# A change to a kernel

A Trainium2 kernel in raw Bass. Each change is traced through the code before it is run; then its result is given, and at the end why.

## The inputs

From the reference program:

~~~python
D_MODEL = 1024
BATCH = 1
SEQ = 256
DEPTH = 2
HEAD_DIM = 64
ROPE_THETA = 500000.0
ROPE_FRAC = 4
EPS = 1e-6
Q_BLOCK = 128
A_WIDTH = D_MODEL // 2
A_GROUPS = 4
A_GDIM = A_WIDTH // A_GROUPS
A_CHUNK = 128
B_HEADS = 8
B_QK_DIM = 32
B_V_DIM = 2 * B_QK_DIM
B_WIDTH = B_HEADS * B_V_DIM
C_WIDTH = D_MODEL // 2
C_KERNEL = 31
D_HEADS = 8
D_KV_GROUPS = 2
D_WIDTH = D_HEADS * HEAD_DIM
CMP_BLOCK = 32
CMP_STRIDE = 16
CMP_HIDDEN = 2 * HEAD_DIM
SLC_BLOCK = 64
SLC_TOPK = 16
WINDOW = 512
MEM_TOKENS = 256
M_HEADS = 4
M_WIDTH = M_HEADS * HEAD_DIM
MIX_WIDTH = A_WIDTH + B_WIDTH + M_WIDTH
EVEN_SPLITS = (A_WIDTH, A_WIDTH, A_WIDTH,
               2 * B_HEADS * B_QK_DIM, 2 * B_HEADS * B_QK_DIM, B_WIDTH, B_WIDTH,
               M_WIDTH, M_WIDTH)
ODD_SPLITS = (C_WIDTH, C_WIDTH, C_WIDTH,
              D_WIDTH, 6 * D_KV_GROUPS * HEAD_DIM, 3 * D_HEADS, D_WIDTH,
              M_WIDTH, M_WIDTH)
EVEN_IN = sum(EVEN_SPLITS)
ODD_IN = sum(ODD_SPLITS)
D_RNN = D_MODEL
def setup_inputs(seed=0):
    out = dict(first_inputs(seed))
    for name, value in second_inputs(seed + 1).items():
        if name != "x":
            out[name + "_2"] = value
    return out
def setup_inputs(seed=0):
    import zlib
    import numpy as np
    out = dict(_drawn_inputs(seed))
    spreads = {}
    factors = {'mem_norm': 7.841,
     'l0_a_vnorm': 4.243,
     'l0_b_qnorm': 2.963,
     'l0_b_knorm': 2.703,
     'l0_b_lk1': 2.986,
     'l0_b_lq2': 8.0,
     'l0_b_subln': 3.196,
     'l0_m_qnorm': 8.0,
     'l0_m_knorm': 8.0,
     'l1_c_conv_b': 3.689,
     'l1_c_norm': 3.106,
     'l1_d_qnorm': 7.143,
     'l1_d_knorm': 7.319,
     'l1_d_cmp_pos_k': 8.0,
     'l1_d_cmp_pos_v': 8.0,
     'l1_m_qnorm': 8.0,
     'l1_m_knorm': 8.0,
     'norm_mix_g_2': 2.896,
     'norm_ffn_g_2': 3.319,
     'lru_ba_2': 8.0,
     'lru_bx_2': 5.959,
     'kv_ada_b_2': 6.417,
     'kv_norm_g_2': 8.0,
     'mla_kv_latent_g_2': 8.0,
     'mla_q_latent_g_2': 8.0,
     'final_g_2': 2.812}
    for name, (base, spread) in spreads.items():
        noise = np.random.default_rng([zlib.crc32(name.encode()), seed]).standard_normal(out[name].shape)
        drawn = base * np.exp(spread * noise) if base else spread * noise
        out[name] = __import__('jax').numpy.asarray(drawn.astype(out[name].dtype))
    for name, factor in factors.items():
        out[name] = (out[name] * factor).astype(out[name].dtype)
    return out
~~~

## The kernel

This version passes the check below. Parts that the changes do not touch are left out, as marked.

~~~python
import math
from contextlib import ExitStack
import numpy as np
import concourse.bass as bass
from concourse import mybir
F32 = mybir.dt.float32
F32R = mybir.dt.float32r
I32 = mybir.dt.int32
U32 = mybir.dt.uint32
ALU = mybir.AluOpType
ACT = mybir.ActivationFunctionType
AX = mybir.AxisListType
P = 128
S = 256
NT = S // P
D = 1024
KD = D // P
# ... lines 18 to 66 left out
    def __call__(self, ins, sem=None, wait=True):
        sem = self.own if sem is None else sem
# ... lines 69 to 74 left out
def build(nc, I, out, upto=99):
    ctx = ExitStack()
    counts = {}
    lasting = lambda name: ctx.enter_context(nc.semaphore(name))
    of_stage, cleared = [], []
    def sem(name):
        of_stage.append(nc.alloc_semaphore(name))
        return of_stage[-1]
# ... lines 83 to 98 left out
    def place(name, shape, dt=F32, size=None):
        n = size or int(np.prod(shape[1:])) * 4
        t = nc.alloc_sbuf_tensor_at(name, list(shape), dt, offset=at[0])
# ... lines 102 to 109 left out
    iota = place("iota_row", [P, P])
    stats = place("stats", [P, 64])
    CS = place("silu_c", [P, KD])
    X = place("x_res", [P, NT, D])
# ... lines 114 to 117 left out
    GROW = place("gate_row", [P, D])
    TMP = place("gated", [P, 512])
    RINGS = at[0] = AUX + 4 * KD * S * 2
    HT = place("h_t", [P, KD, S])
    slot_e1 = place("slot_e1", [P, S])
    slot_e2 = place("slot_e2", [P, S])
    slot_g = place("slot_gate", [P, S])
# ... lines 125 to 135 left out
    assert WORK_END <= TOP, (WORK_END, TOP)
    slots = [nc.alloc_sbuf_tensor_at(f"panel{i}", [P, SLOT // 4], F32, offset=o)
             for i, o in enumerate((PANELS, PANELS + SLOT, WORK_END - SLOT))]
    MOD_RING = WORK_END - SLOT - 16384
    mod_ring = nc.alloc_sbuf_tensor_at("mod_ring", [P, 3, D], F32, offset=MOD_RING)
    CROW = nc.alloc_sbuf_tensor_at("silu_c_row", [P, D], F32, offset=MOD_RING + 12288)
    class Zone:
        def __init__(self):
            self.at, self.n, self.limit = WORK, 0, MOD_RING
        def __call__(self, name, shape, dt=F32):
            self.n += 1
            t = nc.alloc_sbuf_tensor_at(f"{name}_{self.n}", list(shape), dt, offset=self.at)
            self.at += (int(np.prod(shape[1:])) * 4 + 31) // 32 * 32
            assert self.at <= self.limit, (name, self.at, self.limit)
# ... lines 150 to 152 left out
    banks = [bank_pair[:, i, :] for i in range(2)] + [nc.alloc_psum_tensor(f"bank{i}", [P, 512], F32) for i in range(2, 8)]
# ... lines 154 to 173 left out
    pn["even_out"] = wide(I["l0_w_out"], KMIX, D)
# ... lines 175 to 183 left out
    pn["odd_out"] = wide(I["l1_w_out"], KMIX, D)
    lru_panels = lambda n0, groups: panel([rows_by_k(I["lru_w_in_2"][0], KD, n0, 512)], groups)
    pn["lru_rec"] = [lru_panels(D + 512 * i, 2) for i in range(2)]
# ... lines 187 to 191 left out
    pn["lru_out"] = wide(I["lru_w_out_2"][0], KD, D)
    pn["peer_q0"] = wide(I["peer_w_q_2"][0], KD, 2 * D)
# ... lines 194 to 201 left out
    pn["ukv"] = [panel([stacked(I["mla_w_uk_2"], 2, 0, D), stacked(I["mla_w_uv_2"], 2, 2, D)], 8)]
    pn["uq"] = [panel([rows_by_k(I["mla_w_uq_2"][0], 3, 0, MLA_HEADS * QK)], 6)]
    pn["mla_out"] = wide(I["mla_w_o_2"][0], KD, D)
    pn["peer_q1"] = wide(I["peer_w_q_2"][1], KD, 2 * D)
# ... lines 206 to 233 left out
    load_early = []
    def issue_early(sp):
        load_small(sp, load_early)
        load_early.clear()
    def bcast(vec):
        return vec.partition_broadcast(P)
    def keep_streaming(bank, n):
        for _ in range(n):
            nc.tensor.matmul(bank[:, 0:NVT * P], ident[:, :], COLS[:, :], start=True, stop=True, skip_group_check=True)
    class Stage:
        count = 0
    def stage():
        Stage.count += 1
        return Stage.count <= upto
    mod_tiles = [w[n0:n0 + P, :] for w, total in ((I["ada_w_2"][0], 6 * D), (I["ada_w_2"][1], 6 * D), (I["kv_ada_w_2"], 2 * D))
                 for n0 in range(0, total, P)]
# ... lines 250 to 256 stand in the diff
        def load(self, sp, steps):
            while self.loads < min((self.steps_planned + steps) // 2 + 3, self.total // 2):
                q = self.loads
                if q >= 3:
                    sp.wait_ge(mod_used, q - 2)
                sp.dma_start(mod_ring[:, q % 3, :], mod_tiles[q]).then_inc(mod_loaded[q % 3], 16)
                self.loads += 1
            self.steps_planned += steps
        def add(self, f, dve, steps):
            for _ in range(min(steps, self.total - self.steps)):
                q = self.steps // 2
                if self.steps % 2:
                    dve.wait_ge(mod_loaded[q % 3], 16 * (q // 3) + 16)
                    w = mod_ring[:, q % 3, :]
                    f(nc.vector.scalar_tensor_tensor(w, w, 1.0, CROW[:, :], ALU.mult, ALU.mult,
                                                     accum_out=MOD[:, q:q + 1]), mod_used)
                self.steps += 1
    modulation = Modulation()
    def project(name, lhs, evac, owner, K=KD, width=None, chunks=None, ahead=3, mod_steps=0,
# ... lines 276 to 287 left out
        plan = mod_steps if type(mod_steps) is list else [mod_steps] * len(todo)
        before = lambda j: m0 + sum(plan[:max(j, 0)])
# ... lines 290 to 622 left out
    def inverse_root(f, v, y, t, mean_done, root_done, eng, done=None):
# ... lines 624 to 628 left out
    def normed(xn, width=D):
# ... lines 630 to 681 left out
    def rows_at(offset):
        return nc.alloc_sbuf_tensor_at(f"normed_rows{Stage.count}", [P, NT, D], F32, offset=offset)
# ... lines 684 to 696 left out
    def transpose_all(pieces, loads=()):
# ... lines 698 to 703 left out
        with StageBlock() as block:
# ... lines 705 to 717 left out
            def body(eng, who, get):
                f = get.on(eng)
                for i, (dst, src) in enumerate(pieces):
# ... lines 721 to 724 left out
                    parts = dst if type(dst) is list else [(dst, 0, c)]
# ... lines 726 to 737 left out
    def group_norms(f, eng, ss, todo, mean_done, root_done, sq):
# ... lines 739 to 743 left out
        done = []
        for i in range(len(todo) + 2):
            if i < len(todo):
                src, _, _, d = todo[i]
                G = src.shape[1]
                assert G * d <= D // 2
                o = (i % 2) * (D // 2)
# ... lines 751 to 791 left out
    def ropes(f, eng, todo, half, tmp):
        before = None
        room = tmp.shape[1] // 2
        used = [0, 0]
        for i in range(len(todo) + 1):
            now = None
            if i < len(todo):
                x, cos, sin = todo[i]
                p, G, _ = x.shape
                assert 4 * G * half <= room
# ... lines 802 to 817 left out
    def attention(steps, score_banks=(0, 1, 6, 7), beside=None):
# ... lines 819 to 837 left out
        slot = lambda s, x: HT[:, (2 * s + x) % 8, :]
        with StageBlock() as block:
# ... lines 840 to 901 left out
            def _(dve):
# ... lines 903 to 905 left out
                def score(s, x):
# ... lines 907 to 912 left out
                    mask = w["mask"][x] if type(w["mask"]) is list else w["mask"]
# ... lines 914 to 1004 left out
    def pool_constants(f, pool, ident_ready):
# ... lines 1006 to 1014 left out
        f(nc.gpsimd.iota(iota[:, :], pattern=[[1, P]], base=0, channel_multiplier=0,
# ... lines 1016 to 1023 left out
    sq = nc.alloc_sbuf_tensor_at("squares_rows", [P, D], F32, offset=WORK + 18048)
    def first_block():
        if not stage():
            return
        memx = zone("mem_rows", [P, NT, D])
        xn = zone("normed", [P, NT, D])
# ... lines 1030 to 1048 left out
        with StageBlock() as block:
# ... lines 1050 to 1106 left out
            def _(act):
# ... lines 1108 to 1125 left out
                def copy(who, k):
# ... lines 1127 to 1130 left out
                    f(nc.scalar.activation(HT[:, k, :], banks[4 + k % 4][:, 0:S], ACT.Copy, scale=gain[:, k:k + 1]),
# ... lines 1132 to 1144 left out
                for q in range(2 * KD):
# ... lines 1146 to 1148 left out
                    if i == 0:
                        act.wait_ge(of_mem["copied_act" if k % 2 else "copied_dve"], k // 2 + 1)
                        nc.scalar.activation(HTH[:, k, :], HT[:, k, :], ACT.Copy).then_inc(src_high, 1)
# ... lines 1152 to 1168 left out
            def _(dve):
                f = dve_f.on(dve)
                v = nc.vector
                def mean(who):
# ... lines 1173 to 1179 left out
                    f(v.tensor_scalar(stats[:, c:c + NT], stats[:, c:c + NT], 1.0 / D, EPS, ALU.mult, ALU.add), done["mean"])
# ... lines 1181 to 1187 left out
                def copy(who, k):
# ... lines 1189 to 1193 left out
                    f(v.tensor_scalar(HT[:, k, :], banks[4 + k % 4][:, 0:S], gain[:, k:k + 1], None, ALU.mult),
# ... lines 1195 to 1205 left out
                for q in range(2 * KD):
# ... lines 1207 to 1209 left out
                    if i == 0:
                        dve.wait_ge(src_high, k + 1)
                        nc.vector.tensor_tensor(HTL[:, k, :], HT[:, k, :], HTH[:, k, :].bitcast(F32), ALU.subtract)\
# ... lines 1213 to 1272 left out
        def evac(f, who, i, t, bank, free, x_done=None):
# ... lines 1274 to 1307 left out
    def even_input():
# ... lines 1309 to 1326 left out
        room = HT[:, :, :].rearrange("p k s -> p (k s)")
# ... lines 1328 to 1453 left out
        with StageBlock() as block:
# ... lines 1455 to 1462 left out
            def _(dve):
# ... lines 1464 to 1467 left out
                for q, (i, k) in enumerate(slices):
                    if i == 0:
                        dve.wait_ge(src_high, k + 1)
                        nc.vector.tensor_tensor(HTL[:, k, :], HT[:, k, :], HTH[:, k, :].bitcast(F32), ALU.subtract)\
# ... lines 1472 to 1482 left out
                    while debt > 0:
# ... lines 1484 to 1494 left out
                        if type(got) is str:
# ... lines 1496 to 1499 left out
                for got in work:
                    if type(got) is str and got not in at:
# ... lines 1502 to 1506 left out
            def _(pe):
# ... lines 1508 to 1542 left out
                for q, (i, k) in enumerate(slices):
# ... lines 1544 to 1548 left out
                    if q == 0:
                        wait_panel(pe, ps[0])
                        for t in range(NT):
                            last = nc.tensor.matmul(acc_bank(g0 + t)[:, :], HT[:, 0, t * P:(t + 1) * P], slots[ps[0] % 3][:, 0:512],
# ... lines 1553 to 1571 left out
            def _(act):
# ... lines 1573 to 1623 left out
                for q, (i, k) in enumerate(slices):
# ... lines 1625 to 1639 left out
                    if i == 0:
                        nc.scalar.activation(HTH[:, k, :], HT[:, k, :], ACT.Copy).then_inc(src_high, 1)
# ... lines 1642 to 1743 left out
    def conv_tile(name, shape):
        nonlocal conv_room
        t = nc.alloc_sbuf_tensor_at(name, shape, F32, offset=conv_room)
        conv_room += int(np.prod(shape[1:])) * 4
        assert conv_room <= RINGS
# ... lines 1749 to 1775 left out
    def odd_input():
# ... lines 1777 to 1793 left out
        turned_act, turned_dve, _, turn_ahead, turn_behind = turned_rows(odd_rows, [(HT, C("l1_norm", 0, 8), None)])
# ... lines 1795 to 1798 left out
        with StageBlock() as block:
# ... lines 1800 to 1807 left out
            def _(pe):
# ... lines 1809 to 1879 left out
                for i, p in enumerate(ps):
# ... lines 1881 to 1883 left out
                    for t in range(NT):
                        j = 2 * i + t
                        wait_acc_free(pe, group(j))
                        for k in range(KD):
                            if j == 0:
                                turn_ahead(pe, k)
                            last = nc.tensor.matmul(acc_bank(group(j))[:, 0:n], HT[:, k, t * P:(t + 1) * P], w[:, k, :],
# ... lines 1891 to 2290 left out
    def lru_block():
# ... lines 2292 to 2300 left out
        assert gout == g0 + len(order)
# ... lines 2302 to 2310 left out
        turned_act, turned_dve, _, turn_ahead, turn_behind = turned_rows(lru_rows, [(HT, GM[:, 0, :], sh1)])
        with StageBlock() as block:
# ... lines 2313 to 2329 left out
            def _(pe):
                def wide_group(g, w, cols):
                    wait_acc_free(pe, g)
                    for h in range(2):
                        for k in range(KD):
                            if g == g0 and h == 0:
                                turn_ahead(pe, k)
                            last = nc.tensor.matmul(acc_bank(g)[:, h * S:(h + 1) * S],
                                                    w[:, k, cols + h * P:cols + h * P + P], HT[:, k, :],
# ... lines 2339 to 2532 left out
    def peer(l, q_name, rows_in, jobs_in, gate_cols, normed_at=None, gains=None):
# ... lines 2534 to 2540 left out
        IDX = zone("key_index", [P, H, 2, NT, TOPK], U32)
        IDF = zone("key_index_f", [P, H, 2, NT, TOPK])
        FULL = 4
        NC = FULL * TOPK + (TOPK - FULL) * (TOPK // FULL)
        CDF = zone("cand_decode_f", [P, 2, 2, NT * TOPK])
        CAND = zone("candidates", [P, 2, NT, NC])
        CV = zone("cand_values", [P, H, NT, TOPK])
        CI = zone("cand_index", [P, H, NT, TOPK], U32)
        CII = CI[:, :, :, :].bitcast(I32)
        CD = zone("cand_decode", [P, H, 4, NT * TOPK], I32)
        C12F = zone("cand_pair_f", [P, H, 2, NT * TOPK])
        EQ = zone("pick", [P, H, 2 * NT * TOPK, TOPK])
        EN = zone("expert_keys", [P, 3, NT, SLOTS])
        SUM = zone("gate_sums", [P, NT * H])
        UE = zone("early_u", [P, 3, D])
        UT_AT = RINGS + 36864
        ACTED = nc.alloc_sbuf_tensor_at(f"early_acted{l}", [P, EARLY, S], F32, offset=UT_AT)
# ... lines 2558 to 2564 stand in the diff
        v_high, v_low = lasting(f"peer{l}_v_high"), lasting(f"peer{l}_v_low")
        if stage():
            ps = pn[q_name]
            g0 = first_group[ps[0]]
            owners.extend("a" for _ in range(H))
            keys_loaded = small[0] + 16
            scored, sc_ready, keys_done, decode_in, decoded, exp_in, exp_out, high = (
                sem(f"peer{l}_{x}") for x in ("scored", "scores_copied", "keys_done", "pairs",
                                              "decoded", "shifted", "exped", "h_high"))
            early_loaded = [sem(f"peer{l}_early_u_loaded{i}") for i in range(3)]
            keys_copied = sem(f"peer{l}_keys_copied")
            turned_act, turned_dve, turned_there, turn_ahead, turn_behind = turned_rows(rows_in, jobs_in)
            early_acted, early_copied = sem(f"peer{l}_early_acted"), sem(f"peer{l}_early_copied")
            ranked, ranks_turned = sem(f"peer{l}_ranked"), sem(f"peer{l}_ranks_turned")
            HEAD_FIRST = 4
            with StageBlock() as block:
                @block.sync
                def _(sp):
# ... lines 2583 to 2585 left out
                    for n in range(ROUTED):
                        if n >= 3:
                            sp.wait_ge(early_acted, n - 2)
                        sp.dma_start(UE[:, n % 3, :], I["peer_u_2"][l][n * P:(n + 1) * P, :]).then_inc(early_loaded[n % 3], 16)
                @block.tensor
                def _(pe):
# ... lines 2592 to 2604 left out
                    for h in range(H):
# ... lines 2606 to 2608 left out
                        for half in range(2):
                            for k in range(KD):
                                if h == 0 and half == 0:
                                    turn_ahead(pe, k)
                                last = nc.tensor.matmul(acc_bank(g0 + h)[:, half * S:(half + 1) * S],
                                                        panel_block(slots[p % 3], h, half, k), HT[:, k, :],
# ... lines 2615 to 2621 left out
                    for n in range(ROUTED):
                        pe.wait_ge(early_loaded[n % 3], 16 * (n // 3) + 16)
                        if n == ROUTED - 1:
# ... lines 2625 to 2627 left out
                        for k in range(KD):
                            last = nc.tensor.matmul(banks[6 + n % 2][:, 0:S], UE[:, n % 3, k * P:(k + 1) * P], HT[:, k, :],
# ... lines 2630 to 2636 left out
                    pe.wait_ge(early_copied, ROUTED - 2)
                    head_products(0, HEAD_FIRST)
                @block.scalar
                def _(act):
                    f = act_f.on(act)
                    def copy_early(n):
                        act.wait_ge(early_acted, n + 1)
                        nc.scalar.activation(ACTED[:, n, :], banks[6 + n % 2][:, 0:S], ACT.Copy).then_inc(early_copied, 1)
# ... lines 2645 to 2651 left out
                    nc.scalar.activation(HTH[:, :, :], HT[:, :, :], ACT.Copy).then_inc(high, 1)
# ... lines 2653 to 2666 left out
                    for n in range(ROUTED - 2):
# ... lines 2668 to 2675 left out
                    copy_early(ROUTED - 2)
                    for i, slot in enumerate((slot_e1, slot_e2)):
# ... lines 2678 to 2689 left out
                def _(dve):
# ... lines 2691 to 2695 left out
                    f(v.tensor_tensor(HTL[:, :, :], HT[:, :, :], HTH[:, :, :].bitcast(F32), ALU.subtract), wait=False)
# ... lines 2697 to 2703 left out
                    for h in range(H + 2):
# ... lines 2705 to 2778 left out
                        if pairs:
                            dve.wait_ge(dve_order, done["pairs"])
                            n = 2 * NT * TOPK
                            v.tensor_tensor(EQ[:, e, :, :], C12F[:, e, :, :].rearrange("p i s -> p (i s)").unsqueeze(2)
                                            .broadcast_to([P, n, TOPK]),
                                            iota[:, 0:TOPK].unsqueeze(1).broadcast_to([P, n, TOPK]),
# ... lines 2785 to 2813 left out
                        sum_up(h)
                    gw = EN[:, 2, :, :].rearrange("p t (h k) -> p (t h) k", h=H)
                    dve.wait_ge(exp_out, 1)
                    f(v.tensor_reduce(SUM[:, :], gw, AX.X, ALU.add))
                    f(v.reciprocal(SUM[:, :], SUM[:, :]))
                    f(v.tensor_tensor(gw, gw, SUM[:, :].unsqueeze(2).broadcast_to([P, th, TOPK]), ALU.mult))
        NB = N_KEYS
        o = RINGS
        def ring(name, shape, dt=F32):
            nonlocal o
            t = nc.alloc_sbuf_tensor_at(f"{name}{l}", [P] + shape, dt, offset=o)
            o += int(np.prod(shape)) * 4
            assert o <= WORK
            return t
        VR, UR, AA = ring("v_ring", [2, D]), ring("u_ring", [2, D]), ring("activated", [2, S])
        WH, WL = ring("weighted_high", [S], F32R), ring("weighted_low", [S], F32R)
        VP = ring("v_parts", [2, 2, D], F32R)
# ... lines 2831 to 2840 stand in the diff
        CRAW = nc.alloc_sbuf_tensor_at(f"c_row{l}", [P, D], F32, offset=WORK + 3 * 4 * D)
# ... lines 2842 to 2848 stand in the diff
            plain, gated = sem(f"peer{l}_plain_onehots"), sem(f"peer{l}_gated")
            pool_hot, rows_copied = sem(f"peer{l}_pool_onehots"), sem(f"peer{l}_rows_copied")
            table_u = [sem(f"peer{l}_table_u_loaded{i}") for i in range(2)]
            table_acted, table_copied = sem(f"peer{l}_table_acted"), sem(f"peer{l}_table_copied")
            head_acted, head_copied = sem(f"peer{l}_head_acted"), sem(f"peer{l}_head_copied")
            gates_turned, gates_copied = sem(f"peer{l}_gates_turned"), sem(f"peer{l}_gates_copied")
            ACT_TOKENS = 2
# ... lines 2856 to 2862 stand in the diff
                if type(value) is not int or value > 0:
                    eng.wait_ge(s, value)
            def token(n, u):
                return slice(4 * n + u, 4 * n + u + 1) if type(n) is int else bass.ds(4 * n + u, 1)
            row = banks[4][:, 0:P]
            with StageBlock() as block:
                @block.sync
                def _(sp):
                    for n in range(EARLY - ROUTED):
                        if n >= 2:
                            sp.wait_ge(table_acted, n - 1)
                        sp.dma_start(UG[:, n % 2, :], I["peer_u_2"][l][(ROUTED + n) * P:(ROUTED + n + 1) * P, :])\
                            .then_inc(table_u[n % 2], 16)
                    sp.wait_ge(table_acted, EARLY - ROUTED)
                    for b in range(2):
                        sp.dma_start(VR[:, b, :], I["peer_v_2"][l][b * P:(b + 1) * P, :]).then_inc(v_loaded[b], 16)
                @block.vector
                def _(dve):
                    def step(n, s):
                        at_least(dve, built, n - R4 + 1)
                        rows = row.unsqueeze(1)
                        tok = slice(4 * n, 4 * n + ACT_TOKENS) if type(n) is int else bass.ds(4 * n, ACT_TOKENS)
                        nc.vector.tensor_tensor(O1[:, s, 0:ACT_TOKENS, :], rows.broadcast_to([P, ACT_TOKENS, P]),
                                                slot_e1[:, tok].unsqueeze(2).broadcast_to([P, ACT_TOKENS, P]),
                                                ALU.is_equal).then_inc(plain, 1)
                        tok = slice(4 * n, 4 * n + 4) if type(n) is int else bass.ds(4 * n, 4)
                        last = nc.vector.tensor_tensor(O2[:, s, :, :], rows.broadcast_to([P, 4, P]),
                                                       slot_e2[:, tok].unsqueeze(2).broadcast_to([P, 4, P]), ALU.is_equal)
                        if type(n) is int and n == 0:
                            dve.wait_ge(gates_copied, 1)
                        for u in range(ACT_TOKENS, ACT_TOKENS if s == POOL_TWO else POOL_TOKEN):
                            last = nc.vector.tensor_scalar(O1[:, s, u, :], row, slot_e1[:, token(n, u)],
                                                           slot_g[:, token(n, u)], ALU.is_equal, ALU.mult)
                        last.then_inc(hot, 1)
                    nc.vector.tensor_copy(row, iota[:, :]).then_inc(rows_copied, 1)
                    dve.wait_ge(rows_copied, 1)
                    for s in range(R4):
                        step(s, s)
                    with dve.Fori(1, S // 16) as i:
                        for s in range(R4):
                            step(R4 * i + s, s)
                    dve.wait_ge(v_high, 1)
                    nc.vector.tensor_tensor(VL[0], VR[:, 0, :], VH[0].bitcast(F32), ALU.subtract).then_inc(v_low, 1)
                @block.gpsimd
                def _(pool):
                    pool.wait_ge(gates_copied, 1)
# ... lines 2909 to 2915 stand in the diff
                            nc.gpsimd.tensor_scalar(O1[:, n % R4, ACT_TOKENS, :], iota[:, :], slot_e1[:, tok], slot_g[:, tok],
                                                    ALU.is_equal, ALU.mult).then_inc(pool_hot, 1)
                @block.tensor
                def _(pe):
                    def step(n, s):
                        pe.wait_ge(hot, n + 1)
                        pe.wait_ge(pool_hot, n + 1 + (n + R4 - POOL_TWO) // R4)
# ... lines 2923 to 2930 stand in the diff
                        last = nc.tensor.transpose(banks[5][:, t * P:(t + 1) * P], EN[:, 2, t, :], ident[:, :])
                    last.then_inc(gates_turned, 1)
                    head_products(HEAD_FIRST, KD).then_inc(head_acted, 1)
                    for n in range(S // 4):
                        step(n, n % R4)
                        if n < last_step and early_in(n + 1) > early_in(n):
                            b, k = divmod(early_in(n), KD)
                            if k == 0:
                                pe.wait_ge(table_u[b % 2], 16 * (b // 2) + 16)
                                if b >= 2:
# ... lines 2941 to 2947 stand in the diff
                @block.scalar
                def _(act):
                    def gate(n, s):
                        act.wait_ge(plain, n + 1)
                        for u in range(ACT_TOKENS):
                            last = nc.scalar.activation(O1[:, s, u, :], O1[:, s, u, :], ACT.Copy, scale=slot_g[:, token(n, u)])
                        last.then_inc(gated, 1)
                    def store(n, s):
                        act.wait_ge(built, n + 1)
                        tok = slice(4 * n, 4 * n + 4) if type(n) is int else bass.ds(4 * n, 4)
                        nc.scalar.activation(G[:, :, tok], banks[s][:, :].rearrange("p (t e) -> p e t", t=4), ACT.Copy)\
# ... lines 2959 to 2965 stand in the diff
                    gate(0, 0)
                    nc.scalar.activation(stats[:, 56 + l:57 + l], ident[:, 0:1], ACT.Gelu)
                    for n in range(1, S // 4):
# ... lines 2969 to 2975 stand in the diff
                        if n == S // 4 - R4:
                            act.wait_ge(v_loaded[0], 16)
                            nc.scalar.activation(VH[0], VR[:, 0, :], ACT.Copy).then_inc(v_high, 1)
                    store(S // 4 - 1, R4 - 1)
# ... lines 2980 to 2985 stand in the diff
            u_dram, v_dram = I["peer_u_2"][l], I["peer_v_2"][l]
            if l == 0:
                tile_loaded = [sem(f"late_tile_loaded{i}") for i in range(4)]
                tile_used, row_ready = sem("late_tile_used"), sem("late_row_ready")
                TILES = nc.alloc_sbuf_tensor_at("late_tiles", [P, 4, D], F32, offset=WORK)
                crow_loaded = small[0] + 16
                late = [[] for _ in range(NB)]
                for n in range(len(mod_tiles) - EARLY_TILES):
                    late[22 + 3 * n // 2].append(n)
                ROW_AT = 18
            def tiles_at(b):
                return late[b]
            end_at = [WORK + 32768]
            def end_tile(name, shape, dt=F32):
                t = nc.alloc_sbuf_tensor_at(f"{name}{l}", [P] + shape, dt, offset=end_at[0])
                end_at[0] += (int(np.prod(shape)) * 4 + 31) // 32 * 32
                return t
            DIAG, ONES, ROW = end_tile("gate_diag", [KD, P]), end_tile("gate_ones", [P]), end_tile("gate_columns", [D])
            GS, XN, FG = end_tile("gated_sum", [NT, 2, 512]), end_tile("final_rows", [NT, D]), end_tile("final_gain", [D])
            diag_ready, columns_ready, row_stored, gated_done, first_applied, x_dve, x_pool, squared = (
                sem(f"peer{l}_{x}") for x in ("diag_ready", "columns_ready", "row_stored", "sum_gated", "first_applied", "x_dve",
                                              "x_pool", "squared"))
            if l == 0:
                XN = rows_at(normed_at)
                end_act, end_dve = normed(XN)
            out_ready, out_done, mean_done, root_done = (
                sem(f"peer{l}_{x}") for x in ("out_ready", "out_stored", "end_mean", "end_root"))
            fg_there = small[0] + (32 if l == 0 else 16)
# ... lines 3014 to 3039 stand in the diff
                    if l == 0:
                        for b in range(EARLY + 2, NB):
                            if b == ROW_AT:
                                sp.wait_ge(w_full, 16)
                                load_small(sp, [(CRAW[:, :], bcast(I["c_2"][0]))])
                            step(b, b % 2)
                            for n in tiles_at(b):
                                if n == 3:
                                    sp.wait_ge(row_ready, 2)
                                if n < 4:
                                    sp.wait_ge(w_full, 4 * n + 4)
                                else:
                                    sp.wait_ge(tile_used, n - 3)
                                sp.dma_start(TILES[:, n % 4, :], mod_tiles[EARLY_TILES + n]).then_inc(tile_loaded[n % 4], 16)
                        sp.wait_ge(applied, NB)
                        load_panels(sp, pn["dkv"][0] + 2)
                    else:
                        with sp.Fori(EARLY // 2 + 1, NB // 2) as i:
# ... lines 3058 to 3066 left out
                def _(pe):
                    def act_on(b, k):
                        at_least(pe, summed, b - EARLY - 1)
                        pe.wait_ge(ut_low, b - EARLY + 1)
# ... lines 3071 to 3077 left out
                    def apply(b, k, final, opens=False):
                        pe.wait_ge(v_low, b + 1)
# ... lines 3080 to 3089 left out
                        last.then_inc(applied, 1)
                    def step(b, k, acts=True, final=False):
                        if acts:
                            act_on(b + 1, 1 - k)
                        apply(b, k, final, opens=type(b) is int and b == 0)
                    keep_streaming(banks[2], 2)
                    for b in range(EARLY):
                        step(b, b % 2, acts=b + 1 >= EARLY)
                    with pe.Fori(EARLY // 2, NB // 2 - 1) as i:
# ... lines 3099 to 3109 left out
                def pipeline(eng, split_u, split_v, other, first=lambda b, s: None, after=None, lead=EARLY, near_end=None):
                    other(0, 0)
                    def step(b, k, lap, more=True, others=True):
                        late_block = type(b) is not int or b + 1 >= EARLY
                        if more and (late_block or b + 2 >= EARLY):
                            split_u(b + 2, k, lap + 1)
                        if others:
                            if late_block:
                                first(b + 1, 1 - k)
                                split_v(b + 1, 1 - k, lap + k)
                                other(b + 1, 1 - k)
                            else:
                                other(b + 1, 1 - k)
                                split_v(b + 1, 1 - k, lap + k)
                    for b in range(lead):
                        step(b, b % 2, b // 2)
                    if after is None:
                        with eng.Fori(lead // 2, NB // 2 - 1) as i:
                            for k in range(2):
                                step(2 * i + k, k, i)
                    else:
                        for b in range(EARLY, NB - 2):
                            step(b, b % 2, b // 2)
                            after(b)
                    if near_end:
                        near_end()
                    for k in range(2):
                        step(NB - 2 + k, k, NB // 2 - 1, more=False, others=k < 1)
                @block.scalar
                def _(act):
                    def split_u(b, s, lap):
                        act.wait_ge(u_loaded[s], 16 * (lap - EARLY // 2) + 16)
# ... lines 3142 to 3152 stand in the diff
                        if type(b) is int and b < EARLY:
                            at_least(act, weighted, b - 1)
                            nc.scalar.activation(AA[:, s, :], ACTED[:, b, :], ACT.Gelu).then_inc(gelued, 1)
                            return
                        if l == 0 and type(b) is int and b == ROW_AT:
                            act.wait_ge(small_loaded, crow_loaded)
                            for i in range(2):
                                nc.scalar.activation(banks[i], CRAW[:, i * 512:(i + 1) * 512], ACT.Silu).then_inc(row_ready, 1)
                        act.wait_ge(summed, b - EARLY + 1)
                        nc.scalar.activation(AA[:, s, :], AA[:, s, :], ACT.Gelu).then_inc(gelued, 1)
                    pipeline(act, split_u, split_v, gelu, lead=EARLY if l else ROW_AT)
                    f = act_f.on(act)
                    for half in range(2):
                        act.wait_ge(columns_ready, half + 1)
                        nc.scalar.activation(ROW[:, half * 512:(half + 1) * 512], banks[half][:, :], ACT.Copy)\
                            .then_inc(row_stored, 1)
                    sqrt_table()
                    act.wait_ge(x_dve, 1)
                    act.wait_ge(x_pool, 1)
                    f(nc.scalar.activation(XN[:, 0, :], X[:, 0, :], ACT.Square, accum_out=stats[:, 0:1]), squared)
                    act.wait_ge(x_dve, 2)
                    f(nc.scalar.activation(XN[:, 1, 0:512], X[:, 1, 0:512], ACT.Square, accum_out=stats[:, 1:2]), squared)
                    if l == 0:
                        end_act(f, act)
                    else:
                        act.wait_ge(mean_done, 1)
                        f(nc.scalar.activation(stats[:, 4:4 + NT], stats[:, 0:NT], ACT.Sqrt), root_done)
                @block.gpsimd
                def _(pool):
                    f = pool_f.on(pool)
                    pool.wait_ge(gated_done, 2)
                    f(nc.gpsimd.tensor_tensor(X[:, 0, 512:1024], X[:, 0, 512:1024], GS[:, 0, 1, :], ALU.add), x_pool)
                @block.vector
                def _(dve):
                    f = dve_f.on(dve)
                    def split_u(b, s, lap):
# ... lines 3189 to 3196 stand in the diff
                    def split_v(b, s, lap):
                        dve.wait_ge(v_high, b + 1)
                        at_least(dve, applied, b - 1)
                        nc.vector.tensor_tensor(VL[s], v_slot(b, s)[0], VH[s].bitcast(F32), ALU.subtract)\
                            .then_inc(v_low, 1)
                    def sum_parts(b, s):
                        dve.wait_ge(acted, b - EARLY + 1)
                        at_least(dve, weighted, b - 1)
                        nc.vector.tensor_reduce(AA[:, s, :], banks[2 + s][:, :].rearrange("p (a s) -> p s a", a=2),
                                                AX.X, ALU.add).then_inc(summed, 1)
                    def weigh(b, s):
                        dve.wait_ge(gelued, b + 1)
                        g = G[:, b, :] if type(b) is int else G[:, bass.ds(b, 1), :].rearrange("p a s -> p (a s)")
                        nc.vector.tensor_tensor(AA[:, s, :], AA[:, s, :], g, ALU.mult).then_inc(w_full, 1)
                        dve.wait_ge(w_full, b + 1)
                        at_least(dve, applied, b - 1 if type(b) is int and b <= DEEP else b)
                        high, low = weights_at(b)
# ... lines 3214 to 3243 left out
                    for t in range(NT):
                        if t == 0:
                            dve.wait_ge(first_applied, 1)
                        else:
                            dve.wait_ge(applied, NB)
# ... lines 3249 to 3261 left out
                    else:
                        f(nc.vector.tensor_scalar(stats[:, 0:NT], stats[:, 0:NT], 1.0 / D, EPS, ALU.mult, ALU.add), mean_done)
# ... lines 3264 to 3281 left out
    latent_rows = peer(0, "peer_q0", peer_rows, [(HT, GM[:, 1, :], sh2)], g2, LATENT_ROWS_AT, latent_gains)
    assert modulation.steps == modulation.total or upto < 99
# ... lines 3284 to 3291 left out
    VN = zone("v_rows", [P, NT, D])
    QN = zone("q_rows", [P, NT, MLA_HEADS, QK])
    sq = zone("squares", [P, D])
# ... lines 3295 to 3310 left out
    def latent_input():
# ... lines 3312 to 3322 left out
        turned_act, turned_dve, _, turn_ahead, turn_behind = turned_rows(
            latent_rows, [(HKV, GM[:, 4, :], MOD[:, 96:104]), (HT, GM[:, 2, :], sh1)])
# ... lines 3325 to 3330 left out
        with StageBlock() as block:
# ... lines 3332 to 3338 left out
            def _(pe):
# ... lines 3340 to 3372 left out
                for t in range(NT):
                    rows(gq + t, lambda k: HT[:, k, t * P:(t + 1) * P], wq, Q_LORA)
# ... lines 3375 to 3382 left out
                wk = slots[pkv % 3][:, 0:4 * D].rearrange("p (k n) -> p k n", k=4)
# ... lines 3384 to 3398 left out
                for t in range(NT):
                    rows(gu + t, lambda k: QLT[:, k, t * P:(t + 1) * P], wu[:, :, D:], 512)
# ... lines 3401 to 3538 left out
    AO = QN[:, :, :, :].rearrange("p t h d -> p (t h d)")[:, 0:NT * D].rearrange("p (t n) -> p t n", t=NT)
# ... lines 3540 to 3544 left out
    def latent_output():
# ... lines 3546 to 3549 left out
        diag = nc.alloc_sbuf_tensor_at("latent_gate_diag", [P, KD, P], F32, offset=parts_end)
        ones = nc.alloc_sbuf_tensor_at("latent_ones", [P, P], F32, offset=parts_end + KD * P * 4)
# ... lines 3552 to 3573 left out
    peer(1, "peer_q1", peer_rows, [(HT, GM[:, 3, :], sh2)], g2)
# ... lines 3575 to 3594 left out
def kernel(**inputs):
# ... lines 3596 to 3623 left out
    out = nc.dram_tensor("out", (1, S, D), F32, kind="ExternalOutput").ap()
# ... lines 3625 to 3627 left out
~~~

## The check

Each version is built for the chip and then run in the instruction-level simulator with its race detector on. The run must end, and the outputs must be finite and agree with the reference within bounds. A version can fail by a data race, a semaphore race, a deadlock, NaN or inf, wrong values, a read of memory that it has not written, or a refusal by the build. The simulator fills memory that was never written with NaN and refuses most reads of bytes that still belong to an earlier tile.

## Change 1, to the kernel above

~~~diff
--- before.py
+++ after.py
@@ -250,7 +250,7 @@
     mod_loaded = [lasting(f"mod_tile_loaded{i}") for i in range(3)]
     mod_used = lasting("mod_tile_used")
     EARLY_TILES = 42
-    EARLY, ROUTED = 14, 10
+    EARLY, ROUTED = 16, 11
     class Modulation:
         steps, loads, steps_planned = 0, 0, 0
         total = 2 * EARLY_TILES
@@ -2558,7 +2558,7 @@
         head = ROUTED - 1
         def head_products(lo, hi):
             for k in range(lo, hi):
-                last = nc.tensor.matmul(banks[7][:, 0:S], UE[:, head % 3, k * P:(k + 1) * P], HT[:, k, :],
+                last = nc.tensor.matmul(banks[6 + head % 2][:, 0:S], UE[:, head % 3, k * P:(k + 1) * P], HT[:, k, :],
                                         start=(k == 0), stop=(k == KD - 1))
             return last
         v_loaded = [lasting(f"peer{l}_v_loaded{i}") for i in range(2)]
@@ -2831,10 +2831,12 @@
         VH, VL = ([VP[:, 1 - k, x, :] for k in range(2)] for x in range(2))
         assert o == UT_AT
         UTH, UTL = ring("u_t_high", [2, KD, P], F32R), ring("u_t_low", [2, KD, P], F32R)
-        WH2, WL2 = (nc.alloc_sbuf_tensor_at(f"weighted_{x}_early{l}", [P, S], F32R, offset=UT_AT + 14336 + 1024 * i)
+        WH2, WL2 = (nc.alloc_sbuf_tensor_at(f"weighted_{x}_early{l}", [P, S], F32R, offset=UT_AT + 1024 * i)
                     for i, x in enumerate(("high", "low")))
+        VX = nc.alloc_sbuf_tensor_at(f"v_apart{l}", [P, D], F32, offset=UT_AT + 4096)
         DEEP = 12
-        assert EARLY % 2 == 0 and DEEP % 4 == 0 and DEEP == EARLY - 2
+        APART = DEEP + 2
+        assert EARLY == 16 and DEEP == EARLY - 4
         def weights_at(b):
             return (WH2, WL2) if type(b) is int and b < DEEP and b % 2 else (WH, WL)
         G = nc.alloc_sbuf_tensor_at(f"gates{l}", [P, N_KEYS, S], F32, offset=WORK)
@@ -2842,7 +2844,6 @@
         R4 = 4
         O1 = nc.alloc_sbuf_tensor_at(f"onehot1_{l}", [P, R4, 4, P], F32, offset=PANELS)
         O2 = nc.alloc_sbuf_tensor_at(f"onehot2_{l}", [P, R4, 4, P], F32, offset=PANELS + R4 * 2048)
-        O1P = nc.alloc_sbuf_tensor_at(f"onehot1_pool_{l}", [P, R4, P], F32, offset=UT_AT + 14336)
         UG = nc.alloc_sbuf_tensor_at(f"table_u{l}", [P, 2, D], F32, offset=UT_AT - 8192)
         if stage():
             hot, built, stored = sem(f"peer{l}_onehots"), sem(f"peer{l}_built"), sem(f"peer{l}_stored")
@@ -2856,7 +2857,7 @@
             POOL_TOKEN = 3
             POOL_TWO = 1
             spread = KD * (EARLY - ROUTED)
-            last_step = 3 * S // 16
+            last_step = 54
             early_in = lambda n: n * spread // last_step
             early_end = [next(n for n in range(last_step) if early_in(n + 1) == KD * (b + 1)) for b in range(EARLY - ROUTED)]
             def at_least(eng, s, value):
@@ -2909,7 +2910,7 @@
                     for n in range(S // 4):
                         at_least(pool, built, n - R4 + 1)
                         tok = slice(4 * n + POOL_TOKEN, 4 * n + POOL_TOKEN + 1)
-                        nc.gpsimd.tensor_scalar(O1P[:, n % R4, :], iota[:, :], slot_e1[:, tok], slot_g[:, tok],
+                        nc.gpsimd.tensor_scalar(O1[:, n % R4, POOL_TOKEN, :], iota[:, :], slot_e1[:, tok], slot_g[:, tok],
                                                 ALU.is_equal, ALU.mult).then_inc(pool_hot, 1)
                         if n % R4 == POOL_TWO:
                             tok = slice(4 * n + ACT_TOKENS, 4 * n + ACT_TOKENS + 1)
@@ -2923,8 +2924,7 @@
                         pe.wait_ge(gated, n + 1)
                         at_least(pe, stored, n - R4 + 1)
                         for u in range(4):
-                            o1 = O1P[:, s, :] if u == POOL_TOKEN else O1[:, s, u, :]
-                            last = nc.tensor.matmul(banks[s][:, u * P:(u + 1) * P], O2[:, s, u, :], o1,
+                            last = nc.tensor.matmul(banks[s][:, u * P:(u + 1) * P], O2[:, s, u, :], O1[:, s, u, :],
                                                     start=True, stop=True)
                         last.then_inc(built, 1)
                     for t in range(NT):
@@ -2941,7 +2941,7 @@
                                     pe.wait_ge(table_copied, b - 1)
                                 elif b:
                                     pe.wait_ge(head_copied, 1)
-                            last = nc.tensor.matmul(banks[6 + b % 2][:, 0:S], UG[:, b % 2, k * P:(k + 1) * P], HT[:, k, :],
+                            last = nc.tensor.matmul(banks[7 - b % 2][:, 0:S], UG[:, b % 2, k * P:(k + 1) * P], HT[:, k, :],
                                                     start=(k == 0), stop=(k == KD - 1))
                             if k == KD - 1:
                                 last.then_inc(table_acted, 1)
@@ -2959,7 +2959,7 @@
                             .then_inc(stored, 1)
                     def copy_table(n):
                         act.wait_ge(table_acted, n + 1)
-                        nc.scalar.activation(ACTED[:, ROUTED + n, :], banks[6 + n % 2][:, 0:S], ACT.Copy).then_inc(table_copied, 1)
+                        nc.scalar.activation(ACTED[:, ROUTED + n, :], banks[7 - n % 2][:, 0:S], ACT.Copy).then_inc(table_copied, 1)
                     act.wait_ge(gates_turned, 1)
                     nc.scalar.activation(slot_g[:, :], banks[5][:, 0:S], ACT.Copy).then_inc(gates_copied, 1)
                     act.wait_ge(gates_copied, 1)
@@ -2969,7 +2969,7 @@
                         gate(n, n % R4)
                         if n == 1:
                             act.wait_ge(head_acted, 1)
-                            nc.scalar.activation(ACTED[:, head, :], banks[7][:, 0:S], ACT.Copy).then_inc(head_copied, 1)
+                            nc.scalar.activation(ACTED[:, head, :], banks[6 + head % 2][:, 0:S], ACT.Copy).then_inc(head_copied, 1)
                         store(n - 1, (n - 1) % R4)
                         if n - 2 in early_end:
                             copy_table(early_end.index(n - 2))
@@ -2980,6 +2980,7 @@
         if stage():
             u_loaded = [sem(f"peer{l}_u_loaded{i}") for i in range(2)]
             v_deep = [sem(f"peer{l}_v_deep{i}") for i in range(2)]
+            v_apart = sem(f"peer{l}_v_apart")
             ut_high, ut_low, acted, summed, gelued, w_full, w_high, weighted, applied = (
                 sem(f"peer{l}_{x}") for x in ("ut_high", "ut_low", "acted", "summed", "gelued", "w_full", "w_high", "weighted",
                                               "applied"))
@@ -3014,26 +3015,35 @@
             def v_slot(b, k):
                 if type(b) is int and b < DEEP and b % 4 >= 2:
                     return UR[:, k, :], v_deep[k]
+                if type(b) is int and b == APART:
+                    return VX[:, :], v_apart
                 return VR[:, k, :], v_loaded[k]
-            def v_value(b, lap):
-                return 16 * (lap - DEEP // 4) + 16 if type(b) is not int or b >= DEEP else 16 * (b // 4) + 16
+            def v_value(b, lap, k):
+                if type(b) is int and b < DEEP:
+                    return 16 * (b // 4) + 16
+                if type(b) is int and b == APART:
+                    return 16
+                skipped = 1 if k == 0 and (type(b) is not int or b > APART) else 0
+                return 16 * (lap - DEEP // 4 - skipped) + 16
             def rows(b):
                 return slice(b * P, (b + 1) * P) if type(b) is int else bass.ds(b * P, P)
             with StageBlock() as block:
                 @block.sync
                 def _(sp):
                     def step(b, k):
-                        if type(b) is int and b < DEEP + 2:
-                            at_least(sp, v_low, b - 3)
+                        if type(b) is int and b < EARLY:
+                            at_least(sp, v_low, b - 1 if b > APART else b - 3)
+                            if b == APART:
+                                sp.wait_ge(gelued, 8)
                             slot, done = v_slot(b, k)
                             sp.dma_start(slot, v_dram[rows(b), :]).then_inc(done, 16)
                         else:
                             if type(b) is int and b < EARLY + 2:
-                                sp.wait_ge(v_low, b - 3)
+                                sp.wait_ge(v_low, DEEP)
                             else:
                                 sp.wait_ge(ut_low, b - EARLY - 1)
                             sp.dma_start(UR[:, k, :], u_dram[rows(b), :]).then_inc(u_loaded[k], 16)
-                            sp.wait_ge(v_low, b - 1)
+                            sp.wait_ge(v_low, b - 3 if type(b) is int and b == EARLY else b - 1)
                             sp.dma_start(VR[:, k, :], v_dram[rows(b), :]).then_inc(v_loaded[k], 16)
                     for b in range(2, EARLY + 2):
                         step(b, b % 2)
@@ -3142,11 +3152,15 @@
                         at_least(act, acted, b - EARLY - 1)
                         if type(b) is int and b < EARLY + 2:
                             act.wait_ge(gelued, 4 * (b - EARLY) + 4)
+                            if b == EARLY:
+                                act.wait_ge(applied, DEEP)
+                            else:
+                                act.wait_ge(v_low, APART + 1)
                         nc.scalar.activation(UTH[:, s, :, :].rearrange("p a b -> p (a b)"), UR[:, s, :], ACT.Copy)\
                             .then_inc(ut_high, 1)
                     def split_v(b, s, lap):
                         slot, done = v_slot(b, s)
-                        act.wait_ge(done, v_value(b, lap))
+                        act.wait_ge(done, v_value(b, lap, s))
                         at_least(act, applied, b - 1)
                         nc.scalar.activation(VH[s], slot, ACT.Copy).then_inc(v_high, 1)
                     def gelu(b, s):
@@ -3189,8 +3203,7 @@
                         dve.wait_ge(ut_high, b - EARLY + 1)
                         at_least(dve, acted, b - EARLY - 1)
                         if type(b) is int and b < EARLY + 2:
-                            dve.wait_ge(gelued, EARLY)
-                            at_least(dve, applied, DEEP * (b - EARLY))
+                            dve.wait_ge(gelued, 4 * (b - EARLY) + 12)
                         nc.vector.tensor_tensor(UTL[:, s, :, :].rearrange("p a b -> p (a b)"), UR[:, s, :],
                                                 UTH[:, s, :, :].rearrange("p a b -> p (a b)").bitcast(F32),
                                                 ALU.subtract).then_inc(ut_low, 1)
~~~

### Trace

1. The hunks in order.
- `EARLY, ROUTED` go from 14, 10 to 16, 11. This sizes ACTED, the stage loops and most wait values.
- `head_products`: bank 7 becomes `banks[6 + head % 2]`.
- WH2/WL2 move from UT_AT+14336 to UT_AT; new VX [P, D] at UT_AT+4096; `APART` = 14; a new assert.
- O1P is removed; the Pool one-hot goes to `O1[:, n % R4, 3, :]`, and PE reads it there.
- `last_step` goes from 48 to 54.
- Table products and copies: `banks[7 - b % 2]`. The head copy uses bank 6.
- New semaphore `v_apart`; `v_slot`, `v_value` and the SP `step` waits change.
- ACT `split_u` gains waits; `split_v` passes `s`; DVE `split_u` waits on a new gelued value.

2. Layout. The rings from RINGS are VR 8192, UR 8192, AA 2048, WH 1024, WL 1024, VP 16384: 36864, so `assert o == UT_AT` holds. UTH and UTL take 8192 each, UT_AT to +16384. ACTED at 16 × 1024 fills exactly that span. UTH[0] covers rows 0–3, UTH[1] rows 4–7, UTL[0] rows 8–11, UTL[1] rows 12–15. WH2/WL2 cover rows 0 and 1; VX covers rows 4–7, the same bytes as UTH[1]. The ring end is unchanged. The assert holds: 16, and DEEP 12 = 16 − 4.

3. Query stage. Head is 10, in UE slot 1. The load for n=10 waits early_acted 8, so n=7 in that slot is finished. PE waits early_loaded[1] at 16·3+16 = 64; loads 1, 4, 7, 10 make four. Before `head_products(0, HEAD_FIRST)` PE waits early_copied 9, so copies 0–8 are done; bank 6 last held n=8. ACT copies 0–8 in its loop, then `copy_early(ROUTED - 2)` is 9. Row 10 is left to the table stage. The bank of the rank transposes is in lines left out; no collision with bank 6 can be read from the printed lines.

4. Does Pool's one-hot collide in O1? DVE writes columns 0:2 and, except at s=1, column 2; Pool writes column 2 at s=1; ACT gates columns 0 and 1. Column 3 had no writer and now has Pool alone. Pool waits `built` n−3 before reusing the slot; PE waits pool_hot. O1 is 8192 bytes and ends where O2 starts. Without O1P, bytes +14336 to +16384 belong to ACTED rows 14 and 15.

5. Table banks. Head finishes in bank 6. Table b=0 uses bank 7, whose n=9 copy belonged to the previous stage. b=1 uses bank 6 and waits head_copied 1; b=2 uses 7 and waits table_copied 1; b=3 uses 6 with 2; b=4 uses 7 with 3. ACT reads `7 - n % 2`, the same parity. UE lies under G; ACT waits head_acted before `store(0)`, the first G write.

6. Steps of 54. spread = 40 and early_in(n) = 40n//54. Values 8, 16, 24, 32, 40 are reached at n+1 = 11, 22, 33, 44, 54, so early_end = 10, 21, 32, 43, 53 and every `next` finds one. The last product is issued at n=53 (early_in 39: b=4, k=7). ACT copies it at its n=55, row 11+4 = 15. ACT at n=60 waits v_loaded[0], which needs SP past table_acted 5, reached at PE n=53, which needs gated 54 only. No cycle. VR covers HT, and VH[0]/VL[0] cover UG; both sets are written after table_acted 5, so every reader has finished.

7. V blocks and counts. VR[0] carries 0, 4, 8, 12, 16, 18…; VR[1] 1, 5, 9, 13, 15, 17…; UR holds 2, 3, 6, 7, 10, 11; VX holds 14. `v_value`: b=12 lap 6 gives 64, the fourth load. b=13 gives 64, fourth. b=15 lap 7 gives 80, fifth. b=16 lap 8 with skipped 1 gives 80, fifth. b=17 gives 96, sixth. In the dynamic loop `split_v(2i+2, 0, i+1)` subtracts one and `split_v(2i+1, 1, i)` does not, matching.

8. SP waits. For b ≤ 13, v_low b−3 frees block b−4 (b=12: 9 frees 8; b=13: 10 frees 9). b=14: `sp.wait_ge(gelued, 8)` means rows 4–7 are read, so VX may land. b=15: v_low 14 frees block 13 in VR[1]. b=16: v_low 12 frees UR[0] and UR[1] of blocks 10 and 11; v_low 13 then frees VR[0] of block 12. b=17: v_low 16 frees block 15. b=18: ut_low 1 and v_low 17. Each semaphore has one load in flight per slot, since reuse waits for the consumer; the Trainium skill warns about two DMAs sharing one semaphore, and that does not arise here.

9. Weights over ACTED. weigh(1) waits gelued 2 before writing WH2/WL2, so rows 0 and 1 are read. Odd b reuses WH2 after applied b−1. b=12 takes WH after applied 11 (last user 10); b=13 on wait applied b, which frees the single WH. WH2's last user is b=11.

10. U transposed parts over ACTED. ACT split_u(16) writes UTH[0]: it waits gelued 4 (rows 0–3) and applied 12 (block 11 done with WH2). split_u(17) writes UTH[1]: gelued 8 and v_low 15. v_low 15 follows v_high 15, so both ACT and DVE have read VX. DVE split_u(16) writes UTL[0] after gelued 12; 17 writes UTL[1] after gelued 16. Dropping the old `applied` wait from DVE is sound, because WH2 left UTL.

11. Can the new waits deadlock? In ACT and DVE step 14, split_u(16) comes before gelu/weigh(15). It needs u16, which SP issues after v_low 14 (its b=15), produced by split_v(13) in step 12. applied 12 needs apply(11), with work up to step 10. gelued 12 precedes. In step 15, split_u(17) needs u17, which SP issues after v16 (v_low 13); v_low 15 comes from DVE step 13, gelued 16 from ACT step 14. split_v(16) needs v16, already issued. PE act_on(16) needs ut_low 1, from step 14, ahead of apply(15). weigh(14) needs applied 14, that is apply(13), whose v_low 14 came in step 12. All dependencies point backward.

12. ROW_AT = 18 with the new EARLY: SP's range starts at 18, so the row load still happens. It waits w_full 16; CRAW covers G blocks 12–15, read by weigh(15) in step 14, before anything needs u18. ACT's lead of 18 still gives integer b=18 in gelu. For l=1 the loops start at 8 (PE, ACT, DVE) and 9 (SP), matching EARLY 16.

13. Operands: VX is float32 in SBUF on 128 partitions, read by ACT and DVE as VR was. The Pool output is SBUF, legal. No mismatch is found. The riskiest new access is the VX load over ACTED rows 4–7, with UTH[1] reusing those bytes; `sp.wait_ge(gelued, 8)` and `act.wait_ge(v_low, APART + 1)` close it. The forecast is a pass, with the hidden rank-transpose bank as the remaining doubt.

Verdict before the run: it passes the check (chance of passing: 83 in 100).

### Result

The version passed the check. It also gave the right result on a Trainium2 chip.

## Why change 1 passed

A near version failed with a data race:

~~~text
PsumBankConflict: PSUM bank conflict (core 0): Activation READ(bank7) and the earlier PE WRITE(bank7) both use PSUM bank 7, partitions 0-31, and nothing orders them: the earlier instruction is PE instruction #1832 and engine Activation is only synchronized with PE instructions through #1824.
Prior Instruction I-6002 :  PE Matmult out=[dt.float32@bank7_set:[[512, 128], [1, 256]]] in=[dt.float32@h_t_60_set+768:[[2048, 128], [1, 256]], dt.float32@early_u_88_5646_set+1408:[[3072, 128], [1, 128]]] start_tensor_calc=False stop_tensor_calc=False tile_size=(128, 128) tile_position=(0, 0) 
[cut]
~~~

From that version to this one:

~~~diff
--- before.py
+++ after.py
@@ -2559,5 +2559,5 @@
         def head_products(lo, hi):
             for k in range(lo, hi):
-                last = nc.tensor.matmul(banks[7][:, 0:S], UE[:, head % 3, k * P:(k + 1) * P], HT[:, k, :],
+                last = nc.tensor.matmul(banks[6 + head % 2][:, 0:S], UE[:, head % 3, k * P:(k + 1) * P], HT[:, k, :],
                                         start=(k == 0), stop=(k == KD - 1))
             return last
@@ -2942,5 +2942,5 @@
                                 elif b:
                                     pe.wait_ge(head_copied, 1)
-                            last = nc.tensor.matmul(banks[6 + b % 2][:, 0:S], UG[:, b % 2, k * P:(k + 1) * P], HT[:, k, :],
+                            last = nc.tensor.matmul(banks[7 - b % 2][:, 0:S], UG[:, b % 2, k * P:(k + 1) * P], HT[:, k, :],
                                                     start=(k == 0), stop=(k == KD - 1))
                             if k == KD - 1:
@@ -2960,5 +2960,5 @@
                     def copy_table(n):
                         act.wait_ge(table_acted, n + 1)
-                        nc.scalar.activation(ACTED[:, ROUTED + n, :], banks[6 + n % 2][:, 0:S], ACT.Copy).then_inc(table_copied, 1)
+                        nc.scalar.activation(ACTED[:, ROUTED + n, :], banks[7 - n % 2][:, 0:S], ACT.Copy).then_inc(table_copied, 1)
                     act.wait_ge(gates_turned, 1)
                     nc.scalar.activation(slot_g[:, :], banks[5][:, 0:S], ACT.Copy).then_inc(gates_copied, 1)
@@ -2970,5 +2970,5 @@
                         if n == 1:
                             act.wait_ge(head_acted, 1)
-                            nc.scalar.activation(ACTED[:, head, :], banks[7][:, 0:S], ACT.Copy).then_inc(head_copied, 1)
+                            nc.scalar.activation(ACTED[:, head, :], banks[6 + head % 2][:, 0:S], ACT.Copy).then_inc(head_copied, 1)
                         store(n - 1, (n - 1) % R4)
                         if n - 2 in early_end:
~~~

The easiest place to break is the bank that the head block's first products use. With `ROUTED` at 11 the head is block 10. Block 9 is then the last ordinary early block: it sits in bank 7 (`banks[6 + n % 2]`), and its copy, `copy_early(ROUTED - 2)`, comes late on the Scalar engine. The wait printed just before the head's products on PE is `pe.wait_ge(early_copied, ROUTED - 2)`, that is 9, which proves copies 0 to 8. Bank 6, last used by block 8, is therefore free, while bank 7 is not. `banks[6 + head % 2]` picks bank 6.

The near version kept `banks[7]`. Its message names the head product k=3: `early_u` at +1408 is slot 1 plus 384, and `h_t` at +768 is 3 × 256. The Scalar read is not the head's own copy: that copy waits `head_acted`, which a later PE product posts, while the message has the Scalar engine synchronized only through #1824. The printed read of bank 7 that fits is `copy_early(9)`, the copy of block 9. In the kernel before the change the head was 9 and the wait 8, so bank 7's block 7 was already copied.

The table products had to swap parity as well. Their b=0 waits for no copy of the head, and only b=1 waits `head_copied`, so b=0 must use the other bank, `banks[7 - b % 2]`. The deciding order comes from the code; the message and the Trainium skill's PSUM page give the bank rule.

The trace in hindsight. The forecast was right. Steps 3 and 5 decided it: bank 6 last held block 8, covered by `early_copied` 9, and the table starts in bank 7. Step 3 did not spell out that bank 7 still awaits block 9's copy, which is what the near version broke.

Step 6 is false in "which needs gated 54 only". At n=53 PE also waits hot 54, pool_hot 54 + 14 = 68 and stored 50. The no-cycle finding stands.

Step 5's "UE lies under G" rests partly on left-out zone lines, and its stage boundary on the unseen StageBlock. The doubt over the rank-transpose bank is settled for the simulator by the pass; the chip's correct result is separate evidence.

To carry over. When a change shifts the parity of a count that picks alternating PSUM banks, recompute every hard-coded bank and check which copy the existing wait value proves finished. Then check that the next user of the pair starts in the bank that is free.
